# Tile-major DRAM scratch for the q, k, z and gated-a streams, with a slot-major key ring in SBUF

A Trainium2 kernel in raw Bass, reviewed for correctness before it was run.

## The reference

~~~python
import jax, jax.numpy as jnp
from jax import lax
import numpy as np
D_MODEL = 1024
BATCH = 1
SEQ = 2048
DEPTH = 1
DEC_BATCH = 8
DEC_SEQ = 16
PAST_LEN = 128
CHUNK = 64
D_MIX = D_MODEL
D_A = D_MIX // 2
D_B = D_MIX - D_A
N_GROUPS_A = 4
GROUP_DIM_A = D_A // N_GROUPS_A
GMLP_CHUNK = 128
N_HEADS_B = 8
HEAD_DIM_B = D_B // N_HEADS_B
LEFT_CHUNKS = 8
BAND = (LEFT_CHUNKS + 1) * CHUNK
MAX_REL = 128
N_REL = 2 * MAX_REL + 1
D_IN = 3 * D_A + 4 * D_B
ALPHA = (2 * DEPTH) ** 0.25
BETA = (8 * DEPTH) ** -0.25
LN_EPS = 1e-5
kernel_name = "hybrid_gmlp_bandattn_stream_step"
def _layernorm(x, g, b):
    xf = x.astype(jnp.float32)
    mu = jnp.mean(xf, axis=-1, keepdims=True)
    var = jnp.mean(jnp.square(xf - mu), axis=-1, keepdims=True)
    return ((xf - mu) * lax.rsqrt(var + LN_EPS) * g.astype(jnp.float32) + b.astype(jnp.float32)).astype(x.dtype)
def _project(x, w_in, ln_v_g, ln_v_b):
    h = jnp.einsum('bsd,de->bse', x, w_in)
    o = np.cumsum([0, D_A, D_A, D_A, D_B, D_B, D_B, D_B])
    u_a = jax.nn.gelu(h[..., o[0]:o[1]], approximate=False)
    v_a = _layernorm(jax.nn.gelu(h[..., o[1]:o[2]], approximate=False), ln_v_g, ln_v_b)
    z_a = h[..., o[2]:o[3]]
    q = h[..., o[3]:o[4]]
    k = h[..., o[4]:o[5]]
    v_b = h[..., o[5]:o[6]]
    z_b = h[..., o[6]:o[7]]
    return u_a, v_a, z_a, q, k, v_b, z_b
def _sgu_prompt(u, v, w_s, b_s):
    b, s, _ = v.shape
    vc = v.reshape(b, s // GMLP_CHUNK, GMLP_CHUNK, N_GROUPS_A, GROUP_DIM_A)
    mix = jnp.einsum('gts,bnsgc->bntgc', jnp.tril(w_s), vc) + b_s.T[None, None, :, :, None]
    return u * mix.reshape(b, s, D_A)
def _sgu_sample(u, v, w_s, b_s):
    b, n, _ = v.shape
    wm = jnp.tril(w_s)[:, :n, :n]
    vc = v.reshape(b, n, N_GROUPS_A, GROUP_DIM_A)
    mix = jnp.einsum('gts,bsgc->btgc', wm, vc) + b_s[:, :n].T[None, :, :, None]
    return u * mix.reshape(b, n, D_A)
def _rel_bias(table, n_q, n_past, n_k):
    d = jnp.arange(n_q)[:, None] + n_past - jnp.arange(n_k)[None, :]
    idx = jnp.clip(d, -MAX_REL, MAX_REL) + MAX_REL
    return table[:, idx].astype(jnp.float32)
def _band_attn_prompt(q, k, v, rel_table):
    b, s, _ = q.shape
    nc = s // CHUNK
    shp = (b, nc, CHUNK, N_HEADS_B, HEAD_DIM_B)
    qc, kc, vc = q.reshape(shp), k.reshape(shp), v.reshape(shp)
    pad = ((0, 0), (LEFT_CHUNKS, 0), (0, 0), (0, 0), (0, 0))
    kp, vp = jnp.pad(kc, pad), jnp.pad(vc, pad)
    kb = jnp.concatenate([kp[:, o:o + nc] for o in range(LEFT_CHUNKS + 1)], axis=2)
    vb = jnp.concatenate([vp[:, o:o + nc] for o in range(LEFT_CHUNKS + 1)], axis=2)
    src_chunk = jnp.arange(nc)[:, None] - LEFT_CHUNKS + jnp.arange(LEFT_CHUNKS + 1)[None, :]
    valid = jnp.repeat(src_chunk >= 0, CHUNK, axis=1)
    bias = _rel_bias(rel_table, CHUNK, BAND - CHUNK, BAND)
    scores = jnp.einsum('bnqhd,bnkhd->bnhqk', qc, kb).astype(jnp.float32) * (HEAD_DIM_B ** -0.5) + bias[None, None]
    scores = jnp.where(valid[None, :, None, None, :], scores, -jnp.inf)
    p = jax.nn.softmax(scores, axis=-1).astype(v.dtype)
    o = jnp.einsum('bnhqk,bnkhd->bnqhd', p, vb)
    return o.reshape(b, s, D_B), kc.reshape(b, s, N_HEADS_B, HEAD_DIM_B), vc.reshape(b, s, N_HEADS_B, HEAD_DIM_B)
def _band_attn_sample(q, k, v, ck, cv, rel_table):
    b, n, _ = q.shape
    n_past = ck.shape[1]
    shp = (b, n, N_HEADS_B, HEAD_DIM_B)
    qh, kh, vh = q.reshape(shp), k.reshape(shp), v.reshape(shp)
    k_all = jnp.concatenate([ck.astype(kh.dtype), kh], axis=1)
    v_all = jnp.concatenate([cv.astype(vh.dtype), vh], axis=1)
    bias = _rel_bias(rel_table, n, n_past, n_past + n)
    scores = jnp.einsum('bqhd,bkhd->bhqk', qh, k_all).astype(jnp.float32) * (HEAD_DIM_B ** -0.5) + bias[None]
    p = jax.nn.softmax(scores, axis=-1).astype(v.dtype)
    o = jnp.einsum('bhqk,bkhd->bqhd', p, v_all)
    return o.reshape(b, n, D_B), kh, vh
def _merge(x, a_out, z_a, b_out, z_b, w_out, g, bb):
    y = jnp.concatenate([a_out * jax.nn.silu(z_a), b_out * jax.nn.silu(z_b)], axis=-1)
    out = jnp.einsum('bse,ed->bsd', y, w_out)
    return _layernorm(ALPHA * x + out, g, bb)
def setup_inputs(seed: int = 0) -> dict:
    key = jax.random.key(seed)
    ks = jax.random.split(key, 13)
    kv_past = min(LEFT_CHUNKS * CHUNK, PAST_LEN)
    def nrm(k, shape):
        return jax.random.normal(k, shape, jnp.float32)
    return {
        'x_prompt': nrm(ks[0], (BATCH, SEQ, D_MODEL)),
        'x_sample': nrm(ks[1], (DEC_BATCH, DEC_SEQ, D_MODEL)),
        'cache_k': nrm(ks[2], (DEPTH, DEC_BATCH, kv_past, N_HEADS_B, HEAD_DIM_B)),
        'cache_v': nrm(ks[3], (DEPTH, DEC_BATCH, kv_past, N_HEADS_B, HEAD_DIM_B)),
        'w_in': nrm(ks[4], (DEPTH, D_MODEL, D_IN)) * (D_MODEL ** -0.5),
        'w_sgu': nrm(ks[5], (DEPTH, N_GROUPS_A, GMLP_CHUNK, GMLP_CHUNK)) * (GMLP_CHUNK ** -0.5),
        'b_sgu': 1.0 + 0.1 * nrm(ks[6], (DEPTH, N_GROUPS_A, GMLP_CHUNK)),
        'ln_v_g': 1.0 + 0.1 * nrm(ks[7], (DEPTH, D_A)),
        'ln_v_b': 0.02 * nrm(ks[8], (DEPTH, D_A)),
        'rel_bias': 0.2 * nrm(ks[9], (DEPTH, N_HEADS_B, N_REL)),
        'w_out': nrm(ks[10], (DEPTH, D_MIX, D_MODEL)) * (D_MIX ** -0.5 * BETA),
        'ln_g': 1.0 + 0.1 * nrm(ks[11], (DEPTH, D_MODEL)),
        'ln_b': 0.02 * nrm(ks[12], (DEPTH, D_MODEL)),
    }
def reference(x_prompt, x_sample, cache_k, cache_v, w_in, w_sgu, b_sgu, ln_v_g, ln_v_b, rel_bias, w_out, ln_g, ln_b):
    xp, xs = x_prompt, x_sample
    keep = min(LEFT_CHUNKS * CHUNK, xp.shape[1])
    kp_l, vp_l, ks_l, vs_l, gv_l = [], [], [], [], []
    for l in range(DEPTH):
        u_a, v_a, z_a, q, k, v_b, z_b = _project(xp, w_in[l], ln_v_g[l], ln_v_b[l])
        a_out = _sgu_prompt(u_a, v_a, w_sgu[l], b_sgu[l])
        b_out, kh, vh = _band_attn_prompt(q, k, v_b, rel_bias[l])
        kp_l.append(kh[:, -keep:])
        vp_l.append(vh[:, -keep:])
        xp = _merge(xp, a_out, z_a, b_out, z_b, w_out[l], ln_g[l], ln_b[l])
        u_a, v_a, z_a, q, k, v_b, z_b = _project(xs, w_in[l], ln_v_g[l], ln_v_b[l])
        a_out = _sgu_sample(u_a, v_a, w_sgu[l], b_sgu[l])
        b_out, kh, vh = _band_attn_sample(q, k, v_b, cache_k[l], cache_v[l], rel_bias[l])
        ks_l.append(kh)
        vs_l.append(vh)
        gv_l.append(v_a)
        xs = _merge(xs, a_out, z_a, b_out, z_b, w_out[l], ln_g[l], ln_b[l])
    k_prompt_new = jnp.stack(kp_l)
    v_prompt_new = jnp.stack(vp_l)
    k_sample_new = jnp.stack(ks_l)
    v_sample_new = jnp.stack(vs_l)
    gmlp_v_sample_new = jnp.stack(gv_l)
    return (xp, xs, k_prompt_new, v_prompt_new, k_sample_new, v_sample_new, gmlp_v_sample_new)
_drawn_inputs = setup_inputs
def setup_inputs(seed=0):
    import zlib
    import numpy as np
    out = dict(_drawn_inputs(seed))
    spreads = {}
    factors = {'b_sgu': 4.051, 'ln_v_b': 2.957, 'rel_bias': 8.0, 'ln_b': 2.906}
    for name, (base, spread) in spreads.items():
        noise = np.random.default_rng([zlib.crc32(name.encode()), seed]).standard_normal(out[name].shape)
        drawn = base * np.exp(spread * noise) if base else spread * noise
        out[name] = __import__('jax').numpy.asarray(drawn.astype(out[name].dtype))
    for name, factor in factors.items():
        out[name] = (out[name] * factor).astype(out[name].dtype)
    return out
~~~

## The kernel before

This version passed the check below.

Parts that the change does not touch are left out, as marked.

~~~python
import numpy as np
import concourse.bass as bass
from concourse import mybir
from contextlib import ExitStack
P = 128
D = 1024
KC = D // P
SEQ = 2048
SB, SN = 8, 16
T = SEQ + SB * SN
TILES = T // P
PTILES = SEQ // P
GRP = 4
HD = 64
HEADS = 8
PAST = 128
SKEYS = PAST + SN
WIN = 640
CLIP = 128
REL = 6 * P
KEEP = 512
NEAR = 320
CHUNKS = [(0, 512), (512, 512), (1024, 384), (1408, 384), (1792, 384)]
NCH = len(CHUNKS)
PIECES = [(0, 0, 1, 0, 256), (0, 0, 1, 256, 512)] + [(0, k0, k0 + 1, 0, 512) for k0 in range(1, KC)]
PIECES += [(c, k0, k0 + 2, 0, CHUNKS[c][1]) for c in range(1, NCH) for k0 in range(0, KC, 2)]
PIECES_OF = [[m for m, p in enumerate(PIECES) if p[0] == n] for n in range(NCH)]
Z_PIECES = [(0, 1), (1, 2), (2, 4), (4, 6), (6, 8)]
ALPHA = 2.0 ** 0.25
EPS = 1e-5
QSCALE = -(HD ** -0.5)
MASKED = 3.0e38
KR = 6
TAIL = 4
IDLE_PRODUCTS = 8
GROUPS = [("z", 0), ("z", 1)] + [("va", g) for g in range(GRP)]
# ... lines 37 to 39 left out
NGROUPS = len(GROUPS)
SINGLE = range(6, 24)
V_FIRST = 24
SLOT = [None, None, 0, 1, 2, 3, 4, 0, 1, 2, 3, 4, 0, 1, 2, 3, 4, 0, 1, 2, 0, 1, 3, 4, 0, 1, 2, 3]
LOADED_BEFORE = [SLOT[2:i].count(s) for i, s in enumerate(SLOT)]
LOADS_IN = {i: [i + 2] for i in SINGLE}
LOADS_IN.update({6: [7, 8], 22: [24, 25, 26], 23: [27]})
SPLITS_IN = {(i, 2): [i + 1] for i in SINGLE}
SPLITS_IN.update({(23, 0): [24], (23, 1): [25], (23, 2): [26], (23, 3): [27]})
V_EARLY = 13
# ... lines 50 to 54 left out
EVENTS = projections()
DONE = {event: n + 1 for n, event in enumerate(EVENTS)}
# ... lines 57 to 66 left out
BANK, BANK_USED = banks()
def stores():
    place, count, turn = {}, [0] * 4, 0
    for event in EVENTS:
        if event[0] == "chunk":
            kind = GROUPS[event[1]][0]
            slots = [(turn + j) % 4 for j in range({"u": 0, "q": 2, "k": 2}.get(kind, 1))]
            turn += len(slots)
        elif event[0] == "va":
            slots = [2 + event[1] % 2] + ([0] if event[1] == TILES - 1 else [])
            turn = 0
        else:
            slots = [2 + event[1] % 2]
        place[event] = [(s, count[s]) for s in slots]
        for s in slots:
            count[s] += 1
    return place, count
STAGED, STORES = stores()
OPENING_STORES = [len(range(s, 2 * NCH, 4)) for s in range(4)]
STORES_BEFORE_V = [STORES[0], STORES[1], STAGED["v", 0][0][1], STAGED["v", 1][0][1]]
# ... lines 87 to 92 left out
HANDED = counted(("z", "za", "q", "k"))
U_COUNT = counted(("u",))
ZA_COUNT = counted(("za",))
def key_tiles(t):
    return min(t, 4) + 1
UNITS = [(t, p) for t in range(PTILES) for p in range(GRP)]
NU = len(UNITS)
def turned_copies(u):
    return 3 if key_tiles(UNITS[u][0]) > 4 else 1
def before(count):
    out = [0]
    for u in range(NU):
        out.append(out[-1] + count(u))
    return out
COPIES_BEFORE = before(turned_copies)
TURNED_BEFORE = before(lambda u: 4 if key_tiles(UNITS[u][0]) > 4 else 2)
V_CYCLES = TILES - V_EARLY
CYCLES = V_CYCLES + 2 * TILES
START = [V_CYCLES + 2 * n for n in range(TILES)]
STORE = [START[n] + (3 if n < TILES - TAIL else 2) for n in range(TILES)]
X_LOAD = [V_CYCLES, V_CYCLES] + [STORE[n - 2] for n in range(2, TILES)]
POOL_TILES = TILES - TAIL
SLOTS = 4
WO_IN = {V_CYCLES - 2: [(), (0,)], V_CYCLES - 1: [(1,), (2, 3)], V_CYCLES: [(4, 5), (6, 7)]}
STREAM_IN = [V_CYCLES + 3 + 2 * b for b in range(SB)]
def at_cycle(cycle, later):
    return [b for b in range(SB) if STREAM_IN[b] + later == cycle]
def key_runs(t):
    if t == 2:
        return [(0, 1, 0), (0, 3, P)]
    if t < 4:
        return [(0, t + 1, 0)]
    first = (t - 4) % KR
    n = 2 if KR - first in (1, 2) else 3
    return [(first, n, 512 - n * P), ((first + n) % KR, 5 - n, 512)]
def score_columns(t):
    return (key_runs(t)[0][2], 512 if t == 2 else key_tiles(t) * P)
def skewed(s_skew, heads, queries, past, keys):
    first = WIN - 1 - past
    flat = s_skew.rearrange("h i m -> h (i m)")[heads, first:first + queries * REL]
    return flat.rearrange("h (i m) -> i h m", m=REL)[:, :, 0:keys]
def hybrid_stream_step(nc, x, x_t, w_z, w_all, w_o, w_sgu, b_sgu, ln_v_g, ln_v_b, rel_rev, ln_g, ln_b,
                       cache_k, cache_v, y_out, v_all, k_tail, gv_out):
    f32, f32r = mybir.dt.float32, mybir.dt.float32r
    ALU = mybir.AluOpType
    ACT = mybir.ActivationFunctionType
    ctx = ExitStack()
    with ctx:
        def dram(name, shape, dt=f32):
            return nc.dram_tensor(name, shape, dt).ap()
        def sem(name):
            return ctx.enter_context(nc.semaphore(name))
        s_mix = dram("s_mix", [GRP, P, T])
        s_q = dram("s_q", [2, GRP, P, SEQ])
        s_k = dram("s_k", [2, GRP, P, SEQ])
        s_z = dram("s_z", [GRP, P, T])
        s_y = dram("s_y", [GRP, P, T])
        s_rel = dram("s_rel", [HEADS, REL])
        s_skew = dram("s_skew", [HEADS, P, REL + 1])
        base = -(-nc.sbuf_base // 64) * 64
        def at(name, offset, shape, dt=f32):
            return nc.alloc_sbuf_tensor_at(name, [P, *shape], dt, offset=base + offset)
        x_at = [2 * KC * 4 * t0 for t0, _ in CHUNKS]
        xh = [at(f"xh{c}", x_at[c], [KC, n], f32r) for c, (_, n) in enumerate(CHUNKS)]
        xl = [at(f"xl{c}", x_at[c] + 4 * KC * n, [KC, n], f32r) for c, (_, n) in enumerate(CHUNKS)]
        x_raw = [at(f"x_raw{c}", x_at[c] + 4 * KC * n, [KC, n]) for c, (_, n) in enumerate(CHUNKS)]
        ring_at = 2 * KC * 4 * T
        ring = at("ring", ring_at, [5, 2, KC, P], f32r)
        raw = [at(f"raw{s}", ring_at + 8192 * s + 4096, [KC, P]) for s in range(5)]
        here = ring_at + 5 * 8192
        u_at, here = here, here + 4 * T
        u = at("u", u_at, [T])
        zw_h = at("zw_h", ring_at + 4 * 8192, [KC, 2, P], f32r)
        zw_l, zw_raw = at("zw_l", u_at, [KC, 2, P], f32r), at("zw_raw", u_at, [KC, 2, P])
        lnvg, lnvb = at("lnvg", u_at, [512]), at("lnvb", u_at + 2048, [512])
        bs, bss = at("bs", u_at + 4096, [GRP, P]), at("bss", u_at + 6144, [GRP, P])
        st_at, here = here, here + 4 * 2048
        st = [at(f"st{s}", st_at + 2048 * s, [512]) for s in range(4)]
        mixb_at, here = here, here + 2 * 2048
        mixb = [at(f"mixb{s}", mixb_at + 2048 * s, [512]) for s in range(2)]
        rel = at("rel", mixb_at, [512])
        wt_at, here = here, here + 2 * 2048
        wt, wts = at("wt", wt_at, [GRP, P]), at("wts", wt_at + 2048, [GRP, P])
        kf_at, here = here, here + 2560
        kf = at("kf", kf_at, [T - SEQ + KEEP])
        qs, ks = at("qs", here, [GRP, P]), at("ks", here + 2048, [GRP, P])
        ident = at("ident", here + 4096, [P])
        here += 4096 + 512
        minus_half, eps, far = at("minus_half", here, [1]), at("eps", here + 32, [1]), at("far", here + 64, [1])
        stats_v, mv_v, rstd_v = at("stats_v", here + 96, [6]), at("mv_v", here + 128, [2]), at("rstd_v", here + 160, [1])
        spare = at("spare", here + 192, [1])
        here += 224
        slab = ctx.enter_context(nc.sbuf_tensor("slab", [P, (here + base - nc.sbuf_base) // 4], f32))
        q = [at(f"q{s}", x_at[0] + 4096 * s, [2 * GRP, P], f32r) for s in range(2)]
        k = at("k", x_at[0] + 8192, [2 * GRP, KR * P], f32r)
        bias = at("bias", x_at[1], [2 * NEAR + HEADS * NEAR])
        prob = [at(f"prob{s}", x_at[1] + 12800 + 2560 * s, [WIN]) for s in range(SLOTS)]
        pt = [at("pt0", x_at[1] + 27136, [10, P]), at("pt1", u_at, [10, P])]
        low, den, rden = (at(name, x_at[1] + 32256 + 64 * j, [SLOTS + 1]) for j, name in enumerate(("low", "den", "rden")))
        stats_o = at("stats_o", x_at[1] + 32448, [12])
        mv = [at(f"mv_o{s}", x_at[1] + 32512 + 64 * s, [2]) for s in range(2)]
        rstd = [at(f"rstd_o{s}", x_at[1] + 32640 + 64 * s, [1]) for s in range(2)]
        shift = [at(f"shift{s}", x_at[1] + 32672 + 64 * s, [1]) for s in range(2)]
        v = [at(f"v{s}", a, [512]) for s, a in enumerate((mixb_at, mixb_at + 2048, wt_at, wt_at + 2048, x_at[2] + 20480, kf_at))]
        wo_h = [at("wo_h0", x_at[2], [KC, 512], f32r), at("wo_h1", x_at[4], [KC, 512], f32r)]
        z = [at(f"z{s}", x_at[2] + 16384 + 2048 * s, [GRP, P]) for s in range(2)]
        wo_l = [at("wo_l0", x_at[3], [KC, 512], f32r), at("wo_l1", ring_at, [KC, 512], f32r)]
        wo_raw = [at("wo_raw0", x_at[3], [KC, 512]), at("wo_raw1", ring_at, [KC, 512])]
        yh = [at(f"yh{s}", x_at[3 + s] + 16384, [KC, P], f32r) for s in range(2)]
        yl = [at(f"yl{s}", x_at[3 + s] + 20480, [KC, P], f32r) for s in range(2)]
        yr = [at(f"yr{s}", x_at[3 + s] + 20480, [KC, P]) for s in range(2)]
        r = [at(f"r{s}", ring_at + 16384 + 4096 * s, [D]) for s in range(2)]
        gain, offset = at("gain", ring_at + 24576, [D]), at("offset", ring_at + 28672, [D])
        kt = at("kt", ring_at + 32768, [GRP, SKEYS])
        vc = at("vc", ring_at + 35072, [512])
        zs = at("zs", ring_at + 37120, [GRP, P])
        sbias = at("sbias", ring_at + 39168, [SKEYS])
        qd = at("qd", ring_at + 39744, [GRP, 2 * SN])
# ... lines 211 to 214 left out
        s_ps = [ctx.enter_context(nc.psum_tensor(f"s_ps{h}", [P, 1024], f32)) for h in range(2)]
        pt_both = ctx.enter_context(nc.psum_tensor("pt_ps", [P, 2, 8, HD], f32))
        o_ps = ctx.enter_context(nc.psum_tensor("o_ps", [P, 512], f32))
        out_ps = ctx.enter_context(nc.psum_tensor("out_ps", [P, 512], f32))
# ... lines 219 to 245 left out
        handed = sem("handed")
        st_stored = [sem(f"st_stored{s}") for s in range(4)]
        mv_v_ready = sem("mv_v_ready")
        var_v_eps = sem("var_v_eps")
# ... lines 250 to 258 left out
        kf_stored = sem("kf_stored")
        qk_loaded = [sem(f"qk_loaded{s}") for s in range(2)]
        v_loaded = [sem(f"v_loaded{s}") for s in range(2)]
        z_loaded = [sem(f"z_loaded{s}") for s in range(2)]
        y_loaded = [sem(f"y_loaded{s}") for s in range(2)]
        r_loaded = [sem(f"r_loaded{s}") for s in range(2)]
        bias_loaded = sem("bias_loaded")
# ... lines 266 to 296 left out
        vs_loaded = sem("vs_loaded")
        zs_loaded = sem("zs_loaded")
        sbias_loaded = sem("sbias_loaded")
        qd_zero = sem("qd_zero")
# ... lines 301 to 304 left out
        s_rden_ready = sem("s_rden_ready")
        s_normed = sem("s_normed")
        s_turned = sem("s_turned")
        s_copied = sem("s_copied")
        s_weighed = sem("s_weighed")
        so_kept = sem("so_kept")
        so_back = sem("so_back")
        ys_ready = sem("ys_ready")
        def w_high(i):
            return zw_h[:, :, i] if SLOT[i] is None else ring[:, SLOT[i], 0]
        def w_low(i):
            return zw_l[:, :, i] if SLOT[i] is None else ring[:, SLOT[i], 1]
        def w_raw(i):
            return raw[SLOT[i]][:]
        def piece(m):
            c, k0, k1, n0, n1 = PIECES[m]
            return c, (slice(None), slice(k0, k1), slice(n0, n1))
        def key_slots(rows, i, first, count):
            held = k[rows, i, first * P:first * P + P]
            if first + count <= KR:
                return k[rows, i, first * P:(first + count) * P]
            return bass.AP(held.tensor, held.offset, [held.ap[0], [(1 - KR) * P, 2], [1, P]])
        def slot(unit, h):
            return (2 * unit + h) % SLOTS
        def out_bank(half):
            return s_ps[0][:, 0:512] if V_CYCLES + half > NU // 2 and half % 2 else out_ps[:]
        def out_free(half):
            return half - 1 if V_CYCLES + half > NU // 2 else half
        def has_fifth(unit):
            return 0 <= unit < NU and key_tiles(UNITS[unit][0]) > 4
        def closes_tile(unit):
            return 0 <= unit < NU and UNITS[unit][1] == GRP - 1
        block = ctx.enter_context(nc.Block())
        @block.sync
        def _(sp):
            for m in range(len(PIECES)):
                c, held = piece(m)
                t0, _ = CHUNKS[c]
                sp.dma_start(x_raw[c][held], x_t[:, held[1], t0 + held[2].start:t0 + held[2].stop]).then_inc(x_loaded[m], 16)
            def store_chunk(i, c):
                kind, g = GROUPS[i]
                event = ("chunk", i, c)
                t0, n = CHUNKS[c]
                m = min(n, SEQ - t0)
                b, used = BANK[event]
                slots = [s for s, _ in STAGED[event]]
                if kind == "z":
                    sp.wait_ge(evac[b], used + 1)
                    sp.dma_start(s_z[g, :, t0:t0 + n], st[slots[0]][:, 0:n]).then_inc(st_stored[slots[0]], 16)
                if kind == "za":
                    sp.wait_ge(ya_full, ZA_COUNT[event])
                    sp.dma_start(s_y[g, :, t0:t0 + n], st[slots[0]][:, 0:n]).then_inc(st_stored[slots[0]], 16)
                if kind in "qk":
                    dst = s_q if kind == "q" else s_k
                    sp.wait_ge(evac[b], used + 1)
                    for a, s in enumerate(slots):
                        sp.dma_start(dst[a, g, :, t0:t0 + m], st[s][:, 0:m]).then_inc(st_stored[s], 16)
                    if kind == "k" and c == NCH - 1:
                        sp.wait_ge(kf_full, 2 * g + 2)
                        sp.dma_start(k_tail[g, :, :], kf[:]).then_inc(kf_stored, 16)
            def load_mixb(m):
                g, c = divmod(m, NCH)
                t0, n = CHUNKS[c]
                sp.dma_start(mixb[m % 2][:, 0:n], s_mix[g, :, t0:t0 + n]).then_inc(mixb_loaded[m % 2], 16)
            sp.dma_start(wt[:], w_sgu).then_inc(par_loaded, 16)
            sp.wait_ge(zeroed, 1)
            for b in range(SB):
                sp.dma_start(wts[b * SN:(b + 1) * SN, :, b * SN:(b + 1) * SN],
                             w_sgu[0:SN, :, 0:SN]).then_inc(blocks_loaded, 16)
            sp.dma_start(kf[0:HEADS, 0:2 * CLIP + 1], rel_rev).then_inc(rel_loaded, 16)
            for c in range(NCH):
                for i in range(2):
                    store_chunk(i, c)
                if c == 3:
                    sp.wait_ge(rel_shifted, 2)
# ... lines 380 to 390 left out
            for t in range(TILES):
                if t == TILES - 1:
                    sp.wait_ge(vn_ready, TILES)
                    sp.dma_start(gv_out, st[0][:]).then_inc(st_stored[0], 16)
                s = STAGED["va", t][0][0]
                sp.wait_ge(mixed, t + 1)
                sp.dma_start(s_mix[:, :, t * P:t * P + P].rearrange("g c t -> c g t"),
                             st[s][:].rearrange("p (g t) -> p g t", g=GRP)).then_inc(st_stored[s], 16)
            for t in (TILES - 2, TILES - 1):
                s, stored = STAGED["va", t][0]
                sp.wait_ge(st_stored[s], 16 * (stored + 1))
            load_mixb(0)
            load_mixb(1)
            for i in SINGLE:
                for c in range(NCH):
                    if GROUPS[i][0] == "u":
                        m = U_COUNT["chunk", i, c] - 1
                        sp.wait_ge(u_mixed, m + 1)
                        if m + 2 < GRP * NCH:
                            load_mixb(m + 2)
                    store_chunk(i, c)
            def store_v(t):
                (s, _), (b, used) = STAGED["v", t][0], BANK["v", t]
                sp.wait_ge(evac[b], used + 1)
                sp.dma_start(v_all[t * P:t * P + P, :], st[s][:]).then_inc(st_stored[s], 16)
            def load_qk(t):
                at_t = slice(t * P, t * P + P)
                sp.dma_start(q[t % 2][:].bitcast(f32), s_q[:, :, :, at_t].rearrange("a g c t -> c (a g) t")).then_inc(qk_loaded[t % 2], 16)
                sp.dma_start(k[:, :, t % KR * P:t % KR * P + P].bitcast(f32),
                             s_k[:, :, :, at_t].rearrange("a g c t -> c (a g) t")).then_inc(qk_loaded[t % 2], 16)
            def load_v(t):
                s, before = STAGED["v", t][0]
                sp.wait_ge(st_stored[s], 16 * (before + 1))
                sp.dma_start(v[t % KR][:], v_all[t * P:t * P + P, :]).then_inc(v_loaded[t % 2], 16)
            def load_z(t):
                sp.dma_start(z[t % 2][:], s_z[:, :, t * P:t * P + P].rearrange("g c t -> c g t")).then_inc(z_loaded[t % 2], 16)
            def load_y(n):
                if n >= 2:
                    sp.wait_ge(out_done, 2 * n - 2)
                sp.dma_start(yr[n % 2][:, 0:GRP, :], s_y[:, :, n * P:n * P + P].rearrange("k c t -> c k t")).then_inc(y_loaded[n % 2], 16)
            def load_x(n):
                if n >= 2:
                    sp.wait_ge(r_stored[n % 2], 16 * (n // 2))
                sp.dma_start(r[n % 2][:], x[n * P:n * P + P, :]).then_inc(r_loaded[n % 2], 16)
            def load_wo(j):
                h, k0 = j // 4, 2 * (j % 4)
                sp.dma_start(wo_raw[h][:, k0:k0 + 2, :], w_o[h, :, k0:k0 + 2, :]).then_inc(wo_loaded[j], 16)
            def load_keys(b):
                sp.dma_start(kt[:, :, 0:PAST], cache_k[b, :, :, :]).then_inc(k_loaded, 16)
            def load_values(b):
                sp.dma_start(vc[:], cache_v[b, :, :]).then_inc(vs_loaded, 16)
                sp.dma_start(vnew[0:SN, :], v_all[SEQ + b * SN:SEQ + b * SN + SN, :]).then_inc(vs_loaded, 16)
            for t in range(V_EARLY):
                store_v(t)
                if t == 3:
                    sp.wait_ge(proj_done, DONE["v", 3])
                    for s in range(4):
                        sp.wait_ge(st_stored[s], 16 * STORES_BEFORE_V[s])
                    load_qk(0)
                    load_qk(1)
                if t == 7:
                    sp.wait_ge(proj_done, DONE["v", 7])
                    sp.wait_ge(rel_stored, 16 * (2 + HEADS))
                    near = skewed(s_skew, slice(0, HEADS), P, WIN - P, WIN)[:, :, WIN - NEAR:WIN]
                    sp.dma_start(bias[:, 2 * NEAR:].rearrange("p (h j) -> p h j", h=HEADS), near).then_inc(bias_loaded, 16)
                    sp.wait_ge(u_mixed, GRP * NCH)
                    load_v(0)
                    load_v(1)
            for cycle in range(CYCLES + 2):
                t = cycle // 2
                if cycle % 2 == 0 and 1 <= t < PTILES - 1:
                    sp.wait_ge(scored, 2 * GRP * t)
                    load_qk(t + 1)
# ... lines 464 to 489 left out
                for b in at_cycle(cycle, 3):
                    if b < SB - 1:
                        sp.wait_ge(s_weighed, b + 1)
                        load_values(b + 1)
                if cycle % 2 == 1 and 1 <= t < PTILES - 1:
                    sp.wait_ge(weighed, GRP * t)
                    if t == 1:
# ... lines 497 to 504 left out
                    if b < SB - 1:
                        sp.wait_ge(s_scored, b + 1)
                        load_keys(b + 1)
                if cycle == V_CYCLES - 1:
                    sp.wait_ge(proj_done, DONE["v", TILES - 1])
                    for j in range(4, 8):
                        load_wo(j)
                        if j % 2:
                            load_x(j // 2 - 2)
                    store_v(V_EARLY + cycle)
                if cycle == V_CYCLES:
                    load_keys(0)
                    sp.wait_ge(st_stored[3], 16 * STORES[3])
                    sp.wait_ge(st_stored[2], 16 * STORES[2])
                    load_values(0)
                    for h in range(HEADS):
                        src = skewed(s_skew, slice(h, h + 1), SN, PAST, SKEYS)[:, 0, :]
                        sp.dma_start(sbias[h * SN:(h + 1) * SN, :], src).then_inc(sbias_loaded, 16)
                    sp.dma_start(zs[:], s_z[:, :, SEQ:T].rearrange("g c t -> c g t")).then_inc(zs_loaded, 16)
                    sp.dma_start(gain[:], ln_g.partition_broadcast(P)).then_inc(ln_loaded, 16)
                    sp.dma_start(offset[:], ln_b.partition_broadcast(P)).then_inc(ln_loaded, 16)
            for n in range(TILES - 2, TILES):
                for part in range(2):
                    at_d = slice(D // 2 * part, D // 2 * (part + 1))
                    sp.wait_ge(last_ready, 2 * (n - POOL_TILES) + part + 1)
                    sp.dma_start(y_out[n * P:n * P + P, at_d], r[n % 2][:, at_d]).then_inc(r_stored[n % 2], 16)
            for s in range(2):
                n_stores = sum(2 if n >= TILES - 2 else 1 for n in range(s, TILES, 2))
                sp.wait_ge(r_stored[s], 16 * n_stores)
            sp.wait_ge(kf_stored, 16 * GRP)
            for s in range(2):
                sp.wait_ge(st_stored[s], 16 * STORES[s])
                sp.wait_ge(st_stored[2 + s], 16 * STORES[2 + s])
        @block.gpsimd
        def _(pool):
            nc.gpsimd.memset(minus_half[:], -0.5).then_inc(const_ready, 1)
            nc.gpsimd.memset(eps[:], EPS).then_inc(const_ready, 1)
# ... lines 542 to 545 left out
            nc.gpsimd.affine_select(out=ident[:], in_=ident[:], compare_op=ALU.is_equal, fill=0.0, base=0,
                                    pattern=[[-1, P]], channel_multiplier=1).then_inc(const_ready, 1)
            for m, held, need in ((wt, par_loaded, 16), (wts, blocks_loaded, 16 * SB)):
                pool.wait_ge(held, need)
                nc.gpsimd.affine_select(out=m[:], in_=m[:], compare_op=ALU.is_ge, fill=0.0, base=0,
                                        pattern=[[0, GRP], [1, P]], channel_multiplier=-1).then_inc(const_ready, 1)
# ... lines 552 to 556 left out
            for i in SINGLE:
                for c, (t0, n) in enumerate(CHUNKS):
                    if GROUPS[i][0] == "u":
                        m = U_COUNT["chunk", i, c] - 1
                        b, used = BANK["chunk", i, c]
                        pool.wait_ge(mixb_loaded[m % 2], 16 * (m // 2 + 1))
                        pool.wait_ge(evac[b], used + 1)
                        nc.gpsimd.tensor_tensor(u[:, t0:t0 + n], u[:, t0:t0 + n], mixb[m % 2][:, 0:n],
                                                ALU.mult).then_inc(u_mixed, 1)
            pool.wait_ge(proj_done, DONE["v", 7])
# ... lines 567 to 578 left out
            for n in range(TILES):
# ... lines 580 to 583 left out
                if n < POOL_TILES:
# ... lines 585 to 589 left out
                    pool.wait_ge(scaled, n + 1)
                    nc.gpsimd.tensor_tensor(r[n % 2][:], r[n % 2][:], offset[:], ALU.add).then_inc(r_ready, 1)
        @block.scalar
        def _(act):
            def load_z_w(j):
                k_j = slice(*Z_PIECES[j])
                act.dma_start(zw_raw[:, k_j], w_z[:, k_j]).then_inc(z_w_loaded[j], 16)
            def z_high(j):
                k_j = slice(*Z_PIECES[j])
                act.wait_ge(z_w_loaded[j], 16)
                nc.scalar.activation(zw_h[:, k_j], zw_raw[:, k_j], ACT.Copy).then_inc(z_w_high, 1)
# ... lines 601 to 605 left out
            def x_high(pieces):
                for m in pieces:
                    c, held = piece(m)
                    act.wait_ge(x_loaded[m], 16)
                    nc.scalar.activation(xh[c][held], x_raw[c][held], ACT.Copy).then_inc(xh_done, 1)
            def chunk(i, c):
                kind, g = GROUPS[i]
                event = ("chunk", i, c)
                t0, n = CHUNKS[c]
                (b, _), src = BANK[event], bank[BANK[event][0]][:, 0:n]
                act.wait_ge(proj_done, DONE[event])
                if kind == "u":
# ... lines 618 to 621 left out
                    elif c == 2:
                        act.wait_ge(mixed, TILES)
                    nc.scalar.activation(u[:, t0:t0 + n], src, ACT.Gelu).then_inc(evac[b], 1)
                    return
                s, stored = STAGED[event][0]
                if stored:
                    act.wait_ge(st_stored[s], 16 * stored)
                if kind in ("z", "za"):
                    nc.scalar.activation(st[s][:, 0:n], src, ACT.Tanh, scale=0.5).then_inc(handed, 1)
                    return
                scale = QSCALE if kind == "q" else 1.0
# ... lines 633 to 640 left out
                if kind == "k" and c == NCH - 1:
                    nc.scalar.activation(ks[:, g, :], src[:, 256:384], ACT.Copy)
                    nc.scalar.activation(kf[:, 256:640], src, ACT.Copy).then_inc(kf_full, 1)
                nc.scalar.activation(st[s][:, 0:n].bitcast(f32r), src, ACT.Copy, scale=scale).then_inc(handed, 1)
            def copy_v(t):
                (s, stored), (b, _) = STAGED["v", t][0], BANK["v", t]
                act.wait_ge(proj_done, DONE["v", t])
                act.wait_ge(st_stored[s], 16 * stored)
                nc.scalar.activation(st[s][:], bank[b], ACT.Copy).then_inc(evac[b], 1)
            load_z_w(0)
            load_z_w(1)
# ... lines 652 to 670 left out
            for t in range(TILES):
# ... lines 672 to 675 left out
                if t < 2:
                    act.wait_ge(st_stored[t], 16 * OPENING_STORES[t])
                else:
                    act.wait_ge(mix_done, t - 1)
                nc.scalar.activation(st[t % 2][:], bank[b], ACT.Gelu).then_inc(evac[b], 1)
                if t == 3:
                    high(6)
# ... lines 683 to 692 left out
            def copy_turned(unit):
# ... lines 694 to 696 left out
                if n > 4:
                    act.wait_ge(turned, TURNED_BEFORE[unit] + 2)
                    for half in range(2):
                        held = pt[unit % 2][:, 8:10, HD * half:HD * half + HD]
                        nc.scalar.activation(held, fifth_ps[half].rearrange("p (g t) -> p g t", g=2), ACT.Copy).then_inc(pt_copied, 1)
                act.wait_ge(turned, TURNED_BEFORE[unit + 1])
                if unit == 1:
                    act.wait_ge(ya_full, GRP * NCH)
                m = min(8, 2 * n)
                held = pt[unit % 2][:, 0:m, :].rearrange("p g (h t) -> p h g t", h=2)
                nc.scalar.activation(held, pt_both[:, :, 0:m, :], ACT.Copy).then_inc(pt_copied, 1)
            def exponent(unit, h):
                if not 0 <= unit < NU:
# ... lines 710 to 719 left out
            def place_stream(b):
                at_b = slice(b * SN, b * SN + SN)
                if b == 0:
                    act.wait_ge(qd_zero, 1)
# ... lines 724 to 728 left out
            def copy_stream(b):
                if b == 0:
                    act.wait_ge(st_stored[0], 16 * STORES[0])
                else:
                    act.wait_ge(s_weighed, b)
# ... lines 734 to 739 left out
            def y_high_part(n):
                act.wait_ge(y_loaded[n % 2], 16 * (n // 2 + 1))
                if n < PTILES:
                    act.wait_ge(gated, n + 1)
                    nc.scalar.activation(yh[n % 2][:], yr[n % 2][:], ACT.Copy).then_inc(y_high, 1)
                else:
                    act.wait_ge(ys_ready, 2 * SB)
                    nc.scalar.activation(yh[n % 2][:, GRP:KC, :], ysb[:], ACT.Copy)
                    nc.scalar.activation(yh[n % 2][:, 0:GRP, :], yr[n % 2][:, 0:GRP, :], ACT.Copy).then_inc(y_high, 1)
            def centre(n):
                act.wait_ge(shifted, n + 1)
                nc.scalar.activation(r[n % 2][:], r[n % 2][:], ACT.Identity, bias=shift[n % 2][:],
                                     scale=rstd[n % 2][:]).then_inc(centred, 1)
            def high_wo(j):
                h, k0 = j // 4, 2 * (j % 4)
                held = (slice(None), slice(k0, k0 + 2), slice(None))
                act.wait_ge(wo_loaded[j], 16)
                nc.scalar.activation(wo_h[h][held], wo_raw[h][held], ACT.Copy).then_inc(wo_high, 1)
            for cycle in range(CYCLES):
                copy_turned(2 * cycle - 2)
# ... lines 760 to 795 left out
        def _(dve):
            def z_low(j):
                k_j = slice(*Z_PIECES[j])
                dve.wait_ge(z_w_high, j + 1)
                nc.vector.tensor_tensor(zw_l[:, k_j], zw_raw[:, k_j], zw_h[:, k_j].bitcast(f32),
# ... lines 801 to 805 left out
            def x_low(pieces):
                for m in pieces:
                    c, held = piece(m)
                    if m:
                        dve.wait_ge(xh_done, m)
# ... lines 811 to 814 left out
            def chunk(i, c):
# ... lines 816 to 833 left out
                if kind in "qk":
                    s_low, stored = STAGED[event][1]
                    if stored:
                        dve.wait_ge(st_stored[s_low], 16 * stored)
                    nc.vector.scalar_tensor_tensor(out=st[s_low][:, 0:n].bitcast(f32r), in0=src,
                                                   scalar=QSCALE if kind == "q" else 1.0, in1=held,
                                                   op0=ALU.mult, op1=ALU.subtract).then_inc(evac[b], 1)
            nc.vector.memset(st[3][:, 0:P], 1.0).then_inc(warm_ready, 1)
            _, held = piece(0)
            dve.wait_ge(x_loaded[0], 16)
            nc.vector.tensor_copy(xh[0][held], x_raw[0][held]).then_inc(xh_first, 1)
            for j, (k0, k1) in enumerate(Z_PIECES):
                z_low(j)
# ... lines 847 to 866 left out
            def mix_bias(t):
                s, stored = STAGED["va", t][0]
                dve.wait_ge(mix_done, t + 1)
                if stored:
                    dve.wait_ge(st_stored[s], 16 * stored)
                if t == TILES - 1:
                    dve.wait_ge(bss_ready, SB)
# ... lines 874 to 921 left out
            def add_stream_bias(b):
                if b == 0:
                    dve.wait_ge(sbias_loaded, 16 * HEADS)
                    dve.wait_ge(st_stored[0], 16 * STORES[0])
                else:
                    dve.wait_ge(s_turned, 2 * b)
# ... lines 928 to 932 left out
            def normalise(unit, h):
# ... lines 934 to 937 left out
                s, count = slot(unit, h), 2 * unit + h + 1
                dve.wait_ge(expd, count)
                nc.vector.reciprocal(rden[:, s:s + 1], den[:, s:s + 1]).then_inc(rden_ready, 1)
                dve.wait_ge(rden_ready, count)
                nc.vector.tensor_scalar(prob[s][:, lo:n], prob[s][:, lo:n], rden[:, s:s + 1], None,
                                        ALU.mult).then_inc(normed, 1)
# ... lines 944 to 948 left out
            def gate(t):
                dve.wait_ge(z_loaded[t % 2], 16 * (t // 2 + 1))
                if t >= 2:
                    dve.wait_ge(out_done, 2 * t - 2)
# ... lines 953 to 956 left out
            def gate_stream(b):
                at_b = slice(b * SN, b * SN + SN)
                dve.wait_ge(zs_loaded, 16)
                if b == 0:
                    dve.wait_ge(st_stored[2], 16 * STORES[2])
                dve.wait_ge(so_back, b + 1)
                o = o_ps[:, P:2 * P].rearrange("p (g t) -> p g t", g=GRP)
# ... lines 964 to 986 left out
            def finish(n):
# ... lines 988 to 993 left out
                for part in range(2):
                    at_d = slice(D // 2 * part, D // 2 * (part + 1))
                    nc.vector.scalar_tensor_tensor(out=r[n % 2][:, at_d], in0=r[n % 2][:, at_d], scalar=rstd[n % 2][:],
                                                   in1=offset[:, at_d], op0=ALU.mult, op1=ALU.add).then_inc(last_ready, 1)
            def biases(unit):
                if unit < NU:
# ... lines 1000 to 1050 left out
        def _(pe):
# ... lines 1052 to 1130 left out
            def scores(unit):
# ... lines 1132 to 1134 left out
                if p == 0:
                    pe.wait_ge(qk_loaded[t % 2], 32 * (t // 2 + 1))
                if unit == 0:
                    for b in (0, 2):
# ... lines 1139 to 1199 left out
            def turn_stream(b, cycle):
                pe.wait_ge(s_normed, b + 1)
                pe.wait_ge(biased, 4 * cycle + 2)
                nc.tensor.transpose(s_ps[0][:, 0:P], prob_s[:, 0:PAST], ident[:]).then_inc(s_turned, 1)
                nc.tensor.transpose(s_ps[1][0:SN, 0:P], prob_s[:, PAST:SKEYS], ident[:]).then_inc(s_turned, 1)
            def weigh(unit):
                if not 0 <= unit < NU:
# ... lines 1207 to 1238 left out
            def turn_back(b):
                pe.wait_ge(so_kept, b + 1)
                nc.tensor.transpose(o_ps[:, P:2 * P], so[:], ident[:]).then_inc(so_back, 1)
            def project_out(n, h, c0, c1):
                if h == 0 and c0 == 0:
# ... lines 1244 to 1302 left out
def kernel(x_prompt, x_sample, cache_k, cache_v, w_in, w_sgu, b_sgu, ln_v_g, ln_v_b, rel_bias, w_out, ln_g, ln_b):
# ... lines 1304 to 1308 left out
    args = {n: nc.dram_tensor(n, a.shape, mybir.dt.from_np(a.dtype), kind="ExternalInput").ap()
            for n, a in arrays.items()}
    outs = {"y_out": (T, D), "v_all": (T, HEADS * HD), "k_tail": (GRP, P, T - SEQ + KEEP), "gv_out": (SB * SN, 512)}
    for n, shape in outs.items():
        args[n] = nc.dram_tensor(n, shape, mybir.dt.float32, kind="ExternalOutput").ap()
# ... lines 1314 to 1323 left out
~~~

## The change

The scratch tensors `s_q`, `s_k`, `s_z` and `s_y` are laid out by token tile, so that everything a partition needs for one tile is one contiguous run in DRAM. The projection stores scatter each chunk into 128-token pieces, and the per-tile loads become plain copies of `s_q[t]`, `s_k[t]`, `s_z[t]` and `s_y[n]`. The key ring `k` takes the matching order, slot first and then high/low and group, so a tile's keys land as one 4 KiB run per partition. `key_slots` returns the strided view over slots that the score products stream.

~~~diff
--- before.py
+++ after.py
@@ -142,12 +142,12 @@
             return nc.dram_tensor(name, shape, dt).ap()
         def sem(name):
             return ctx.enter_context(nc.semaphore(name))
         s_mix = dram("s_mix", [GRP, P, T])
-        s_q = dram("s_q", [2, GRP, P, SEQ])
-        s_k = dram("s_k", [2, GRP, P, SEQ])
-        s_z = dram("s_z", [GRP, P, T])
-        s_y = dram("s_y", [GRP, P, T])
+        s_q = dram("s_q", [PTILES, P, 2, GRP, P])
+        s_k = dram("s_k", [PTILES, P, 2, GRP, P])
+        s_z = dram("s_z", [TILES, P, GRP, P])
+        s_y = dram("s_y", [TILES, P, GRP, P])
         s_rel = dram("s_rel", [HEADS, REL])
         s_skew = dram("s_skew", [HEADS, P, REL + 1])
         base = -(-nc.sbuf_base // 64) * 64
         def at(name, offset, shape, dt=f32):
@@ -183,9 +183,9 @@
         spare = at("spare", here + 192, [1])
         here += 224
         slab = ctx.enter_context(nc.sbuf_tensor("slab", [P, (here + base - nc.sbuf_base) // 4], f32))
         q = [at(f"q{s}", x_at[0] + 4096 * s, [2 * GRP, P], f32r) for s in range(2)]
-        k = at("k", x_at[0] + 8192, [2 * GRP, KR * P], f32r)
+        k = at("k", x_at[0] + 8192, [KR, 2 * GRP, P], f32r)
         bias = at("bias", x_at[1], [2 * NEAR + HEADS * NEAR])
         prob = [at(f"prob{s}", x_at[1] + 12800 + 2560 * s, [WIN]) for s in range(SLOTS)]
         pt = [at("pt0", x_at[1] + 27136, [10, P]), at("pt1", u_at, [10, P])]
         low, den, rden = (at(name, x_at[1] + 32256 + 64 * j, [SLOTS + 1]) for j, name in enumerate(("low", "den", "rden")))
@@ -319,12 +319,12 @@
         def piece(m):
             c, k0, k1, n0, n1 = PIECES[m]
             return c, (slice(None), slice(k0, k1), slice(n0, n1))
         def key_slots(rows, i, first, count):
-            held = k[rows, i, first * P:first * P + P]
             if first + count <= KR:
-                return k[rows, i, first * P:(first + count) * P]
-            return bass.AP(held.tensor, held.offset, [held.ap[0], [(1 - KR) * P, 2], [1, P]])
+                return k[rows, first:first + count, i, :]
+            held = k[rows, first, i, :]
+            return bass.AP(held.tensor, held.offset, [held.ap[0], [(1 - KR) * 2 * GRP * P, 2], [1, P]])
         def slot(unit, h):
             return (2 * unit + h) % SLOTS
         def out_bank(half):
             return s_ps[0][:, 0:512] if V_CYCLES + half > NU // 2 and half % 2 else out_ps[:]
@@ -345,21 +345,27 @@
                 kind, g = GROUPS[i]
                 event = ("chunk", i, c)
                 t0, n = CHUNKS[c]
                 m = min(n, SEQ - t0)
+                tile0, n_tiles, m_tiles = t0 // P, n // P, m // P
+                def tiles(held):
+                    return held.rearrange("c (t j) -> c t j", j=P)
                 b, used = BANK[event]
                 slots = [s for s, _ in STAGED[event]]
                 if kind == "z":
                     sp.wait_ge(evac[b], used + 1)
-                    sp.dma_start(s_z[g, :, t0:t0 + n], st[slots[0]][:, 0:n]).then_inc(st_stored[slots[0]], 16)
+                    sp.dma_start(s_z[tile0:tile0 + n_tiles, :, g, :].rearrange("t c j -> c t j"),
+                                 tiles(st[slots[0]][:, 0:n])).then_inc(st_stored[slots[0]], 16)
                 if kind == "za":
                     sp.wait_ge(ya_full, ZA_COUNT[event])
-                    sp.dma_start(s_y[g, :, t0:t0 + n], st[slots[0]][:, 0:n]).then_inc(st_stored[slots[0]], 16)
+                    sp.dma_start(s_y[tile0:tile0 + n_tiles, :, g, :].rearrange("t c j -> c t j"),
+                                 tiles(st[slots[0]][:, 0:n])).then_inc(st_stored[slots[0]], 16)
                 if kind in "qk":
                     dst = s_q if kind == "q" else s_k
                     sp.wait_ge(evac[b], used + 1)
                     for a, s in enumerate(slots):
-                        sp.dma_start(dst[a, g, :, t0:t0 + m], st[s][:, 0:m]).then_inc(st_stored[s], 16)
+                        sp.dma_start(dst[tile0:tile0 + m_tiles, :, a, g, :].rearrange("t c j -> c t j"),
+                                     tiles(st[s][:, 0:m])).then_inc(st_stored[s], 16)
                     if kind == "k" and c == NCH - 1:
                         sp.wait_ge(kf_full, 2 * g + 2)
                         sp.dma_start(k_tail[g, :, :], kf[:]).then_inc(kf_stored, 16)
             def load_mixb(m):
@@ -413,22 +419,20 @@
                 (s, _), (b, used) = STAGED["v", t][0], BANK["v", t]
                 sp.wait_ge(evac[b], used + 1)
                 sp.dma_start(v_all[t * P:t * P + P, :], st[s][:]).then_inc(st_stored[s], 16)
             def load_qk(t):
-                at_t = slice(t * P, t * P + P)
-                sp.dma_start(q[t % 2][:].bitcast(f32), s_q[:, :, :, at_t].rearrange("a g c t -> c (a g) t")).then_inc(qk_loaded[t % 2], 16)
-                sp.dma_start(k[:, :, t % KR * P:t % KR * P + P].bitcast(f32),
-                             s_k[:, :, :, at_t].rearrange("a g c t -> c (a g) t")).then_inc(qk_loaded[t % 2], 16)
+                sp.dma_start(q[t % 2][:].bitcast(f32), s_q[t].rearrange("c a g j -> c (a g) j")).then_inc(qk_loaded[t % 2], 16)
+                sp.dma_start(k[:, t % KR].bitcast(f32), s_k[t].rearrange("c a g j -> c (a g) j")).then_inc(qk_loaded[t % 2], 16)
             def load_v(t):
                 s, before = STAGED["v", t][0]
                 sp.wait_ge(st_stored[s], 16 * (before + 1))
                 sp.dma_start(v[t % KR][:], v_all[t * P:t * P + P, :]).then_inc(v_loaded[t % 2], 16)
             def load_z(t):
-                sp.dma_start(z[t % 2][:], s_z[:, :, t * P:t * P + P].rearrange("g c t -> c g t")).then_inc(z_loaded[t % 2], 16)
+                sp.dma_start(z[t % 2][:], s_z[t]).then_inc(z_loaded[t % 2], 16)
             def load_y(n):
                 if n >= 2:
                     sp.wait_ge(out_done, 2 * n - 2)
-                sp.dma_start(yr[n % 2][:, 0:GRP, :], s_y[:, :, n * P:n * P + P].rearrange("k c t -> c k t")).then_inc(y_loaded[n % 2], 16)
+                sp.dma_start(yr[n % 2][:, 0:GRP, :], s_y[n]).then_inc(y_loaded[n % 2], 16)
             def load_x(n):
                 if n >= 2:
                     sp.wait_ge(r_stored[n % 2], 16 * (n // 2))
                 sp.dma_start(r[n % 2][:], x[n * P:n * P + P, :]).then_inc(r_loaded[n % 2], 16)
@@ -519,9 +523,9 @@
                     load_values(0)
                     for h in range(HEADS):
                         src = skewed(s_skew, slice(h, h + 1), SN, PAST, SKEYS)[:, 0, :]
                         sp.dma_start(sbias[h * SN:(h + 1) * SN, :], src).then_inc(sbias_loaded, 16)
-                    sp.dma_start(zs[:], s_z[:, :, SEQ:T].rearrange("g c t -> c g t")).then_inc(zs_loaded, 16)
+                    sp.dma_start(zs[:], s_z[TILES - 1]).then_inc(zs_loaded, 16)
                     sp.dma_start(gain[:], ln_g.partition_broadcast(P)).then_inc(ln_loaded, 16)
                     sp.dma_start(offset[:], ln_b.partition_broadcast(P)).then_inc(ln_loaded, 16)
             for n in range(TILES - 2, TILES):
                 for part in range(2):
~~~

## The check

The check is the build for the chip, then a run in the instruction-level simulator with its race detector on. The run must end, and the outputs must be finite and agree with the reference within bounds. The ways it can end:

A. it passes
B. a data race: two accesses to the same memory (SBUF, PSUM or DRAM) that nothing orders, a PSUM bank conflict among them
C. a semaphore race: a wait that different increments can meet, or an increment or clear that is not ordered with a wait and can change what the wait sees
D. deadlock or hang: instructions wait on each other for ever, whether the build finds the cycle, the simulator stops, or the run times out
E. NaN or inf turns up in an output or on the way
F. wrong values: finite, but they differ from the reference by more than the check allows
G. a read of memory that was never written or still holds another tile's data, or an access out of bounds
H. the build refuses the kernel: no space, an operand or instruction that the hardware rules do not allow, or a check of the builder such as low-precision accumulation
I. the chip stops the program with an error

## The review, before the run

**Key ring, layout and views.** `k` goes from `[2 * GRP, KR * P]` to `[KR, 2 * GRP, P]`. It stays 6·8·128·4 = 24576 bytes at `x_at[0] + 8192`, ending exactly at `x_at[1]`.
- `load_qk` writes `k[:, t % KR]` from `s_k[t].rearrange("c a g j -> c (a g) j")`. Index i is still a·GRP + g.
- The plain view `k[rows, first:first + count, i, :]` has slot step 2·GRP·P = 1024 elements.
- The wrapped view is built only when `first + count > KR`. Working `key_runs` for first = 0..5 gives (0,3)(3,2); (1,3)(4,2); (2,3)(5,2); (3,3)(0,2); (4,2)(0,3); (5,2)(1,3). Only (5,2) wraps.
- Its step is (1 − 6)·1024 = −5120, from slot 5 to slot 0 at the same i. This is right, and it fits a 16-bit step.
- Every step after dim 0 stays inside the partition's 6144-element row. The Trainium skill's SBUF page requires this.

**Shape of the moving operand.** The plain case is now 3-D against score columns that were previously matched by a 2-D view. The wrapped case already returned `[rows, 2, 128]`, so products with a 3-D moving operand were already accepted. The largest run is four tiles (t = 3), which is 512 columns. The one-tile runs (t = 0, and the first of t = 2) carry a size-1 dim, which is harmless.

**Key ring, ordering.** `sp.wait_ge(scored, 2 * GRP * t)` precedes `load_qk(t + 1)`, so tiles up to t − 1 are finished. Tile t may be reading tiles t − 4..t, while the write goes to slot (t + 1) % 6 = (t − 5) % 6, which is none of them. `qk_loaded` still gets 2 × 16 per tile, against `32 * (t // 2 + 1)`.

**Stores.** `CHUNKS` starts at 0, 512, 1024, 1408 and 1792, so `tile0` is 0, 4, 8, 11 and 14. Lengths of 512 and 384 give 4, 4, 3, 3 and 3 tiles.
- For q and k the last chunk has m = 256, so tiles 14 and 15 are written and all 16 are covered.
- z and za cover tiles 0..16.
- The destination is `[c, t, j]` and the source `tiles(st[s][:, 0:n])` is `[c, t, j]`, so the shapes agree. `s_mix` stores already use this 3-D form.
- Each piece is 128·4 = 512 bytes, and partitions stay outermost. Descriptor counts are about 512 per store, far below the per-engine limit on the Trainium skill's DMA page.

**DRAM ordering.** Stores in flight now interleave in 512-byte pieces, but their elements are disjoint. The old chunk stores of one group interleaved row by row in the same way. Every q, k, z and za store precedes the V phase. SP waits on all four `st_stored[s]` up to `STORES_BEFORE_V[s]` before the first `load_qk`, and later loads follow in SP's order. No wait or increment changed.

**Staging reuse.** Engines still wait `st_stored[s] >= 16 * stored` before rewriting `st[s]`. There is still one increment of 16 per store.

**Loads.**
- `z[t % 2][:]` and `s_z[t]` are both `[P, GRP, P]`.
- `yr[n % 2][:, 0:GRP, :]` matches `s_y[n]`.
- `zs` reads `s_z[TILES - 1]`, which is tile 16, the old `SEQ:T`.
- `q[t % 2]` receives `[P, 8, 128]`, its unchanged layout.
- No dtype changes; the bitcasts remain.

**Uninitialised reads and numerics.** Every tile that is loaded has been stored, and slots 0..t are loaded before tile t is scored. The arithmetic is unchanged.

**Least trusted place.** The score products sit in omitted lines. If one of them indexes `k` directly, or relies on a 2-D result from `key_slots`, it would break the build or the values. The wrapped case argues against the second. All visible users of `k` and of the four scratch tensors were converted.

Chances: A 92%, B 2%, C 0.5%, D 0.5%, E 0.5%, F 2%, G 0.5%, H 2%, I 0%.

Forecast: A

## The result

The version passed the check. It also gave the right result on a Trainium2 chip.

## Which parts matter

Each of these was run through the same check:

- the change without its part at lines 417 to 426 (from `at_t = slice(t * P, t * P + P)`) of the kernel before: was refused by the build ("IndexError: slice (Some(0), Some(128), None) for dimension 3 is out of range [0, 4] for [16, 128, 2, 4, 128] /   line 1320, in kernel: hybrid_stream_step(nc, **args) /   line 338, in hybrid_stream_step: @block.sync")
- the change without its part at lines 430 to 523 (from `sp.dma_start(yr[n % 2][:, 0:GRP, :], s_y[:, :, n * P:n * P + P].rearra`) of the kernel before: was refused by the build ("IndexError: slice (Some(0), Some(128), None) for dimension 2 is out of range [0, 4] for [17, 128, 4, 128] /   line 1318, in kernel: hybrid_stream_step(nc, **args) /   line 338, in hybrid_stream_step: @block.sync")

## Why

**Stores.** The scratch tensors become tile-major, and each store still covers exactly the tokens of its chunk. `tile0, n_tiles, m_tiles = t0 // P, n // P, m // P` is exact because every chunk starts and ends on a multiple of 128. The starts give tiles 0, 4, 8, 11 and 14, with lengths of 4, 4, 3, 3 and 3 tiles. For q and k the last chunk has m = 256, so `m_tiles` is 2 and tiles 14 and 15 close the 16 tiles. Using `n_tiles` there would have named tile 16 of a 16-tile tensor (not run).

**Which side carries the permutation.** The rearrangement to `[c, t, j]` is made on the DRAM side, by `.rearrange("t c j -> c t j")`. The SBUF side, `tiles(st[s][:, 0:m])`, keeps the partition in dim 0. Putting the tile dim first on the SBUF side would have made a later dim step partitions. The Trainium skill's page "DMA: Bandwidth & Descriptors" says such a pattern builds and runs but mis-addresses (not run here).

**Loads.** `s_q[t]`, `s_k[t]`, `s_z[t]`, `s_y[n]` and `s_z[TILES - 1]` each pick one tile. The index order a, g is the same in stores and loads, and `"c a g j -> c (a g) j"` keeps i = a·GRP + g.

The two runs with a part left out show that the loads must move with the layout. With the old `load_qk` and `load_z`, the build refused a slice of 0 to 128 on a dimension of size 4 of `[16, 128, 2, 4, 128]`. With the old `load_y` and `zs` load, it refused the same slice on `[17, 128, 4, 128]`. Both are loud failures, because the token slice landed on the group dimension.

**Key ring.** `k` keeps its 24576 bytes, so it still ends at `x_at[1]`. In `key_slots`, the plain run is `k[rows, first:first + count, i, :]`, with a slot step of 1024 elements. A run wraps only as (5, 2), which `key_runs` gives where (t − 4) % 6 is 2 or 5, that is t = 6, 9, 12 and 15. There the step `(1 - KR) * 2 * GRP * P` is −5120 and goes from slot 5 to slot 0 at the same i.

The old step `(1 - KR) * P`, which is −640, would have been a slip that stays in bounds. For i = 0 it goes from element 5120 to 4480, which is slot 4, index 3. That is inside the tensor and already written, so tiles 6, 12 and 15 would have scored finite but wrong keys. At tile 9, slot 4 is also where `load_qk(10)` writes, and nothing orders that write with tile 9's products, so there the slip is a data race as well (not run).

**Ring reuse.** `sp.wait_ge(scored, 2 * GRP * t)` stands before `load_qk(t + 1)`, so tile t − 1 has been scored. The write goes to slot (t + 1) % 6, last used for tile t − 5, while tile t reads tiles t − 4 to t. Moving the slot to the outer dimension does not change which slots are live.

**Store before load.** SP waits `sp.wait_ge(st_stored[s], 16 * STORES_BEFORE_V[s])` on all four staging slots before `load_qk(0)`. Each store and each load is still one DMA with one increment of 16, so no count moved. Pieces of different stores now alternate in DRAM every 512 bytes, but they share no element.

**Not settled.** No run isolates the store changes, the new shape of `k` or the new step in `key_slots`. The score products are in omitted lines, so their acceptance of the 3-D view from the plain branch is shown only by the pass and the run on the chip. Nothing shows whether the contiguous loads are faster, or what the shorter store pieces cost.

## On a chip

A simulator pass alone leaves open whether every access pattern addresses the same bytes on silicon. Of an SBUF-side DMA pattern that steps partitions in a later dim, the Trainium skill's page "DMA: Bandwidth & Descriptors" says that it builds and runs but lands elsewhere. The code avoids that form, since `tiles` keeps the partition in dim 0, and this version also gave the right result on a Trainium2 chip. Its speed there is not shown.

## The review in hindsight

The forecast was right. The step that decided it was working `key_runs` for all six values of `first`, finding that only (5,2) wraps, and checking the new step: "Its step is (1 − 6)·1024 = −5120, from slot 5 to slot 0 at the same i." That is a place in the visible code where a stale number would stay in bounds and read the wrong keys.

The second deciding step was matching every converted load to its store by shape and tile range. The two refused builds confirm that such a pairing is needed.

The review also closed the question of a 3-D moving operand with a line of the kernel before: the wrapped branch already returned a two-slot view there. It rightly kept the omitted score products as the least trusted place.

One point was thin. "Every step after dim 0 stays inside the partition's 6144-element row" treats the SBUF rule for `k`. The same concern for the SBUF side of the new stores was covered by the `[c, t, j]` shapes and "partitions stay outermost", without saying why the permutation must sit on the DRAM side.

## What to carry to other kernels

When a scratch layout changes, list every store, load and hand-built view of it, and check each one's index order, tile range and strides. Stale slices may be refused by the build, as both left-out parts were here, but a hand-written step can stay in bounds, so recompute it with numbers for every case that uses it. Keep the partition in dim 0 of the SBUF side of a DMA and do the permutation on the DRAM side. Then check that a ring's live slots and each semaphore's increments per trip are the same as before.
